# A change to a kernel

A Trainium2 kernel in raw Bass. Each change is traced through the code before it is run; then its result is given, and at the end why.

## The inputs

From the reference program:

~~~python
D_MODEL = 1024
BATCH = 1
SEQ = 512
DEPTH = 1
HEAD_DIM = 64
ATTN_SCALE = HEAD_DIM ** -0.5
SWA_Q_HEADS = 8
SWA_KV_HEADS = 2
SWA_GROUP = SWA_Q_HEADS // SWA_KV_HEADS
SWA_WINDOW = 128
SWA_BLOCK = 128
MOBA_HEADS = 8
MOBA_BLOCK = 256
MOBA_TOPK = 3
MOBA_Q_CHUNK = 32
NUM_BUCKETS = 32
MAX_EXACT = NUM_BUCKETS // 2
MAX_DISTANCE = 2048
N_ATTN_HEADS = SWA_Q_HEADS + MOBA_HEADS
SWA_Q_W = SWA_Q_HEADS * HEAD_DIM
SWA_KV_W = SWA_KV_HEADS * HEAD_DIM
MOBA_W = MOBA_HEADS * HEAD_DIM
N_BRANCHES = 2
IN_WIDTHS = (SWA_Q_W, SWA_KV_W, SWA_KV_W, MOBA_W, MOBA_W, MOBA_W, D_MODEL, D_MODEL)
IN_TOTAL = SWA_Q_W + 2 * SWA_KV_W + 3 * MOBA_W + N_BRANCHES * D_MODEL
D_FF = 4 * D_MODEL
N_MOD = 6
RMS_EPS = 1e-6
DEPTH_2 = 2
CHUNK = 64
N_A = DEPTH_2 // 2
N_B = DEPTH_2 - N_A
CONV_WIDTH = 3
N_HEADS = 16
HEAD_DIM_2 = D_MODEL // N_HEADS
D_FF_2 = -(-8 * D_MODEL // (3 * 256)) * 256
Q_BLOCK = 128
LN_EPS = 1e-5
DEEPNORM_ALPHA = (2.0 * DEPTH_2) ** 0.25
def setup_inputs(seed=0):
    out = dict(first_inputs(seed))
    for name, value in second_inputs(seed + 1).items():
        if name != "x":
            out[name + "_2"] = value
    return out
def setup_inputs(seed=0):
    import zlib
    import numpy as np
    out = dict(_drawn_inputs(seed))
    spreads = {}
    factors = {'norm1_g': 8.0,
     'norm2_g': 3.367,
     'attn_sinks': 64.0,
     'final_g': 2.922,
     'b_ada_2': 4.093,
     'w_ada_kv_2': 2.913,
     'b_ada_kv_2': 8.0,
     'w_k_2': 5.517,
     'w_f_2': 8.0,
     'b_f_2': 8.0,
     'attn_w_q_2': 5.52}
    for name, (base, spread) in spreads.items():
        noise = np.random.default_rng([zlib.crc32(name.encode()), seed]).standard_normal(out[name].shape)
        drawn = base * np.exp(spread * noise) if base else spread * noise
        out[name] = __import__('jax').numpy.asarray(drawn.astype(out[name].dtype))
    for name, factor in factors.items():
        out[name] = (out[name] * factor).astype(out[name].dtype)
    return out
~~~

## The kernel

This version passes the check below. Parts that the changes do not touch are left out, as marked.

~~~python
import math
from contextlib import ExitStack
import numpy as np
import concourse.bass as bass
from concourse import mybir
F = mybir.dt.float32
R = mybir.dt.float32r
ALU = mybir.AluOpType
ACT = mybir.ActivationFunctionType
P = 128
T = 512
D = 1024
KT = D // P
# ... lines 14 to 19 left out
NW = 2
NRAW = 2
# ... lines 22 to 26 left out
_n = 0
# ... lines 28 to 55 left out
class Signal:
    def __init__(self, sem):
        self.sem, self.n, self.at = sem, 0, {}
    def up(self, *event, by=1):
        self.n += by
        return self.also(*event, by=by)
    def also(self, *event, by=1):
        assert self.at.setdefault(event, self.n) == self.n, event
        return by
# ... lines 65 to 67 left out
    def wait_ge(self, signal, *event):
        if self.counting:
            return
        value = signal.at[event]
        if value > self.met.get(signal.sem.name, 0):
            self.met[signal.sem.name] = value
            self.eng.wait_ge(signal.sem, value)
class Counting:
    def step(self, *a, **k):
        return self
# ... lines 78 to 84 stand in the diff
def plan_b(w, c0):
    SLOTS.append(("B", w, 0, c0))
def plan_ffn2(l):
# ... lines 88 to 94 left out
        for hf in range(2):
# ... lines 96 to 123 left out
AT_FOX = len(SLOTS)
for _g in range(4):
    plan_b("w_k_2", 256 * _g)
    plan_b("w_v_2", 256 * _g)
AT_O = len(SLOTS)
# ... lines 129 to 135 stand in the diff
       "swa": ["v0", "v1", "+t0", "v2", "v3", "+t1"]}
LEAD = {"causal": [8, 8, 8, 9, 10, 11, 12, 12], "swa": [10, 11, 12, 12, 12, 13]}
# ... lines 138 to 143 left out
def job_units(job):
    kind, slot = job
# ... lines 146 to 176 left out
        for _ in range(n):
# ... lines 178 to 199 left out
    for n, kind in enumerate(kinds):
# ... lines 201 to 203 left out
        for at, step in enumerate(seq):
# ... lines 205 to 216 left out
    for _ in units:
# ... lines 218 to 230 left out
ADA = []
# ... lines 232 to 244 left out
ADA_SUMS, ADA_LOADS, ADA_REST, ADA_BUF = {}, {}, {}, {}
def stream_ada():
    nxt = ADA_STREAM
    for name, first, hold, end, rate, nbuf in ADA_PARTS:
# ... lines 249 to 266 left out
def build(nc, a, out_t, scratch):
    with ExitStack() as ctx:
        names = [0]
        def sb(stack, shape, dt):
            names[0] += 1
            return stack.enter_context(nc.sbuf_tensor(f"t{names[0]}", [P] + shape, dt))
        banks = ctx.enter_context(nc.psum_tensor("ps", [P, 8 * T], F))
        psum = [banks[:, T * i:T * (i + 1)] for i in range(8)]
        x_t = sb(ctx, [KT, T], F)
        raw = sb(ctx, [NRAW, 2048], F)
        WH = sb(ctx, [NW, 2048], R)
        WL = sb(ctx, [NW, 2048], R)
        H_t = sb(ctx, [2, KT, T], R)
        csb = [sb(ctx, [D], F) for _ in range(2)]
# ... lines 281 to 287 left out
        ada_mem, norm_mem = {}, {}
        def norm_memory(stack):
            m = [sb(stack, [T], F)[:, :] for _ in range(6)]
            return dict(acc=m[0], rs=m[1], sq=m[2:4], tm=m[4:6], s=m[4], dsum=m[5])
# ... lines 292 to 332 left out
        with ExitStack() as ph:
            Q2 = sb(ph, [16, T], R)
            with ExitStack() as inner:
                KVt = sb(inner, [12288], R)
                pt2 = sb(inner, [2, 1280], R)
                QF = [sb(inner, [T], R) for _ in range(2)]
# ... lines 339 to 348 stand in the diff
        def halves(t):
            return t[:, 0, :, :], t[:, 1, :, :]
# ... lines 351 to 357 left out
        X = [x_t[:, k, :] for k in range(KT)]
        HH = halves(H_t)
# ... lines 360 to 362 left out
        blocks = [slice(i * P, (i + 1) * P) for i in range(4)]
# ... lines 364 to 378 left out
        def v_view(b):
            return b[:, 4096:6144].rearrange("p (s t n) -> p s t n", s=2, t=4)
# ... lines 381 to 386 stand in the diff
            return vec[:, VCOL[name] + 8 * l:VCOL[name] + 8 * l + 8]
        def mcol(v, k):
            return mods[:, v * 8 + k:v * 8 + k + 1]
        def slot_view(t, n):
            kt, w = SHAPE[SLOTS[n][0]]
            return t[:, n % NW, :].rearrange("p (kt n) -> p kt n", kt=kt)
        V0, V1 = 6, 12
        def head1(h):
            if h < 8:
                t, g = h // 2, h // 4
                kv = KV1[0]
                return dict(kind="swa", sink=small[:, h:h + 1], q=Qa[:, h, :], qt=("qa", t),
# ... lines 399 to 401 left out
                            r0=64 * (h % 2), s0=64 * g, table=h, width=256)
# ... lines 403 to 438 left out
        def signals(text):
            return [Signal(ctx.enter_context(nc.semaphore(n))) for n in text.split()]
        mm, = signals("matmul_group_done")
        raw_in = signals("raw0_landed raw1_landed")
# ... lines 443 to 446 left out
        cst_in, vec_in, sink_in, bf_in, tab_in, hot_in, wf_in = signals(
            "consts_landed vecs_landed sinks_landed bf_landed table_landed hot_landed wf_landed")
        rows_out, skew_a, skew_b, keep_out, out_done = signals(
            "bias_rows_stored skew0_stored skew1_stored x_kept out_stored")
        keep_in = signals("x_back0 x_back1 x_back2 x_back3")
# ... lines 452 to 457 stand in the diff
        p_lo, p_sum, p_ew, p_x, p_zero, p_fox = signals(
# ... lines 459 to 465 stand in the diff
        def lows_of(name):
            return p_lo if name == "h1" else d_lo
        def slot_lo(on, n):
            on.wait_ge(w_lo_p if n in PIECED else w_lo_d, "slot", n)
# ... lines 470 to 476 left out
        def program_pe(pe, on):
            slot, freed = [0], {}
            def take(kind, w, r0, c0):
                n = slot[0]
                assert SLOTS[n] == (kind, w, r0, c0), (n, SLOTS[n], kind, w, r0, c0)
                slot[0] += 1
                return n
            def claim(b):
                for signal, event in freed.pop(b, ()):
                    on.wait_ge(signal, *event)
            def mm3(o, wh, wl, xh, xl, first, last):
                pe.matmul(o, wh, xh, start=first, stop=False)
                pe.matmul(o, wh, xl, start=False, stop=False)
                return pe.matmul(o, wl, xh, start=False, stop=last)
            def of_h(site):
                return lambda k: (HH[0][:, k, :], HH[1][:, k, :], [(lows_of(site), (site, k))])
            def highs_first(s, n, src, bset, name):
                hi, lo = slot_view(WH, n), slot_view(WL, n)
                for kt in range(4):
                    xh, xl, ready = src(kt)
# ... lines 497 to 507 left out
                ins.then_inc(mm.sem, mm.up("slot", n))
# ... lines 509 to 548 left out
                            ins.then_inc(mm.sem, mm.up("slot", n))
                        else:
                            mm.also("slot", n)
            def norm_shift(site, spare, signal, *event):
                claim(spare)
                on.wait_ge(signal, *event)
                pe.matmul(psum[spare][:, :], ones, X[0], start=True, stop=True).then_inc(mm.sem, mm.up(site, "shift"))
                freed[spare] = [(a_norm, (site, "shift"))]
# ... lines 557 to 577 left out
                    ins.then_inc(mm.sem, mm.up(site, "sums"))
                    claim(7)
                    pe.matmul(d[:, :], ones, m["dsum"], start=True, stop=True).then_inc(mm.sem, mm.up(site, "mean"))
# ... lines 581 to 592 left out
                    ins.then_inc(mm.sem, mm.up(site, "sums"))
# ... lines 594 to 600 left out
                ins.then_inc(mm.sem, mm.up(site, "rs"))
# ... lines 602 to 634 left out
                ins.then_inc(mm.sem, mm.up("turned", st, h, g))
# ... lines 636 to 650 left out
                pe.matmul(o, vl, ph, start=False, stop=j == 3, skip_group_check=True).then_inc(mm.sem, mm.up("sum", st, h, j))
# ... lines 652 to 794 left out
            def ffn2(l, site, AC, h, spare):
                def act_of(n):
                    return lambda k: (AC[n % 2][:, 0, k % 4, :], AC[n % 2][:, 1, k % 4, :], [(d_lo, ("act2", l, n, k % 4))])
                for f in range(5):
# ... lines 799 to 825 left out
                                    ins.then_inc(mm.sem, mm.up("dn", l, 4, i // 4, i % 4))
# ... lines 827 to 830 left out
                    gemm_a(f"gate{l}", 0, 512 * f, 2, of_h(h), 0, ("gt", l, n), lambda i, n=n: [(a_evac, ("gt", l, n, i))],
                           normed=None if f else h, mid=(lambda: norm_shift(site, spare, x_res, "dn", l, 4, 0)) if f == 4 else None)
# ... lines 833 to 850 left out
            for hf in range(2):
                gemm_a("attn_w_q_2", 0, 512 * hf, 2, lambda k: (hq[0][:, k, :], hq[1][:, k, :], [(d_lo, ("hq", k))]), hf,
                       ("q2", hf), lambda i, hf=hf: [(d_lo, ("q2", 4 * hf + i))], first=forget if hf else None,
                       normed=None if hf else "hq")
# ... lines 855 to 864 left out
            for g, banks in ((1, (0, 1)), (2, (2, 4)), (3, (6, 0))):
                n = take("B", "attn_w_o_2", 0, 256 * g)
                for i in range(2):
                    o_tile(n, 2 * g + i, range(8), banks[i])
                    if g == 1 and not i:
# ... lines 870 to 876 stand in the diff
        for g in range(4):
            kv_of[f"fk{g}"] = kv_of[f"fv{g}"] = KV2[g % 2]
        def kv_free(on, name):
            if name in ("k0", "v0"):
                on.wait_ge(mm, "sum", 1, 7, 3)
            elif name in ("fk0", "fv0"):
                on.wait_ge(mm, "end", "q")
            elif name in ("fk1", "fv1"):
                on.wait_ge(mm, "end", "q")
                on.wait_ge(d_fox, "sum rows")
            elif name in ("fk2", "fv2", "fk3", "fv3"):
                on.wait_ge(mm, "sum", 2, 4 * int(name[2]) - 5, 3)
# ... lines 889 to 916 left out
        def weights_turned(st, h, g, bank):
            kind = heads[st][h]["kind"]
            n, b0 = len(group_blocks(kind, g)) * P, TBASE[kind][TGROUPS[kind][g][0]]
            return psum[bank][:, 0:n], pts[st][:, 0, b0:b0 + n], pts[st][:, 1, b0:b0 + n]
        def turned_free(on, st, h, g):
            if h:
                last = {"causal": g, "swa": 2 * g + 1}[heads[st][h - 1]["kind"]]
                if last < 4:
                    on.wait_ge(mm, "sum", st, h - 1, last)
# ... lines 926 to 931 left out
        HALVES = {s: [(f"h{s[1]}", k) for k in range(KT)] for s in ("n1", "n2", "n3", "n4", "n6")}
        HALVES["n5"] = [("hq", k) for k in range(KT)] + [("h5", k) for k in range(KT)]
        HALVES_OF = {"hq": hq}
# ... lines 935 to 940 stand in the diff
        HIDDEN = {c: at for at, c in enumerate(chunks())}
        LAST_POOL = [5, 6, 7]
        LAST_ORDER = [0, 1, 5, 2, 6, 3, 4, 7]
        last_g, last_b = vec8("ln2_g_2", 1), vec8("ln2_b_2", 1)
        def program_act(act, on):
            slot = [0]
            def convert(n):
                on.wait_ge(raw_in[n % NRAW], "landed", n)
                if n >= NW:
                    on.wait_ge(mm, "slot", n - NW)
                act.activation(WH[:, n % NW, :], raw[:, n % NRAW, :], ACT.Copy).then_inc(w_hi.sem, w_hi.up("slot", n))
# ... lines 952 to 956 left out
                act.activation(WH[:, n % NW, s], raw[:, n % NRAW, s], ACT.Copy).then_inc(w_hi.sem, w_hi.up("slot", n, c))
            def take(count):
                for _ in range(count):
                    slot[0] += 1
                    if slot[0] < len(SLOTS) and slot[0] not in PIECED:
                        convert(slot[0])
            def square(site, k, signal, *event):
                m = norm_mem[site]
                if k == 5:
                    act.activation(cols[:, 4:5], rmse, ACT.Sqrt)
                on.wait_ge(signal, *event)
                if k >= 3:
                    on.wait_ge(d_norm, "acc", site, k - 2)
                dst = m["sq"][(k - 1) % 2] if k else m["acc"]
                act.activation(dst, X[k], ACT.Square).then_inc(a_norm.sem, a_norm.up(site, "sq", k))
# ... lines 972 to 981 left out
            def shift(site, spare):
                on.wait_ge(mm, site, "shift")
                act.activation(norm_mem[site]["s"], psum[spare][:, :], ACT.Copy, scale=8.0).then_inc(
                    a_norm.sem, a_norm.up(site, "shift"))
# ... lines 986 to 1024 left out
                    act.activation(sg_b[k], psum[bank][:, :], ACT.Copy).then_inc(a_evac.sem, a_evac.up("gate", k))
# ... lines 1026 to 1160 left out
                        a_norm.sem, a_norm.up("silu", 1))
# ... lines 1162 to 1202 left out
                            a_evac.sem, a_evac.up("gt", l, n, i))
# ... lines 1204 to 1209 left out
                            a_hi.sem, a_hi.up("act2", l, n, i))
# ... lines 1211 to 1277 left out
            for g in (2, 3):
                if g == 3:
                    take(1)
                for k in (2 * g, 2 * g + 1):
                    square("n6", k, x_res, "op", k)
# ... lines 1283 to 1290 stand in the diff
            on.wait_ge(vec_in, "landed")
            for k in LAST_ORDER[:-1]:
                if k in LAST_POOL:
                    on.wait_ge(p_x, "n7", "times", k)
                else:
                    on.wait_ge(d_norm, "n7", "times", k)
                act.activation(X[k], X[k], ACT.Identity, bias=last_b[:, k:k + 1], scale=last_g[:, k:k + 1]).then_inc(
                    a_norm.sem, a_norm.up("n7", "scaled", k))
        def program_dve(dve, on):
            slot = [0]
            def convert(n):
                on.wait_ge(w_hi, "slot", n)
                dve.tensor_tensor(WL[:, n % NW, :], raw[:, n % NRAW, :], WH[:, n % NW, :].bitcast(F), ALU.subtract).then_inc(
                    w_lo_d.sem, w_lo_d.up("slot", n))
# ... lines 1305 to 1315 left out
                ins.then_inc(d_ada.sem, d_ada.up("sum", j))
# ... lines 1317 to 1319 left out
            def take(count, sums=True):
                for _ in range(count):
                    n = slot[0]
                    slot[0] += 1
                    if n + 1 < len(SLOTS) and n + 1 not in PIECED:
                        convert(n + 1)
                    if sums:
                        sums_at(n)
            def silu(which, *parts):
                on.wait_ge(a_norm, "silu", which)
                w = D // len(parts)
                for i, b in enumerate(parts):
                    c = csb[which][:, w * i:w * (i + 1)]
                    ins = dve.tensor_tensor(c, c, b[:, 0:w], ALU.mult)
                ins.then_inc(d_ada.sem, d_ada.up("silu", which))
# ... lines 1335 to 1353 left out
            def residual(k, bank, gate, mod, event, *before):
                on.wait_ge(*before)
                on.wait_ge(d_cols, "mod", mod)
                on.wait_ge(mm, *event)
                return dve.scalar_tensor_tensor(out=X[k], in0=psum[bank][:, :], scalar=gate, in1=X[k], op0=ALU.mult,
                                                op1=ALU.add)
            def sum7(site, *event):
                d = norm_mem[site]["dsum"]
                on.wait_ge(x_res, *event)
                on.wait_ge(p_sum, "dsum", site, 6)
                dve.tensor_tensor(d, d, X[7], ALU.add).then_inc(d_norm.sem, d_norm.up("dsum", site))
            def add(site, k):
                m = norm_mem[site]
                on.wait_ge(a_norm, site, "sq", k)
                if k > 1:
                    on.wait_ge(d_norm, "acc", site, k - 1)
                dve.tensor_tensor(m["acc"], m["acc"], m["sq"][(k - 1) % 2], ALU.add).then_inc(
                    d_norm.sem, d_norm.up("acc", site, k))
            def shift(site, *before):
                on.wait_ge(a_norm, site, "shift")
                for k in range(KT):
                    on.wait_ge(*before[k])
                    dve.tensor_tensor(X[k], X[k], norm_mem[site]["s"], ALU.subtract).then_inc(
                        d_norm.sem, d_norm.up(site, "shifted", k))
# ... lines 1378 to 1413 left out
                        d_norm.sem, d_norm.up(site, "times", k))
# ... lines 1415 to 1420 left out
            def low_half(lo, src, hi, *event):
                on.wait_ge(a_hi, *event)
                dve.tensor_tensor(lo, src, hi.bitcast(F), ALU.subtract).then_inc(d_lo.sem, d_lo.up(*event))
# ... lines 1424 to 1467 left out
                    dve.tensor_tensor(sm, sm, es, ALU.add).then_inc(d_soft.sem, d_soft.up("total", st, h))
# ... lines 1469 to 1508 left out
            ins.then_inc(d_ada.sem, d_ada.up("silu", 0))
# ... lines 1510 to 1682 left out
                            d_evac.sem, d_evac.up("up", l, n, i))
# ... lines 1684 to 1692 left out
                        x_res.sem, x_res.up("dn", l, n, k))
# ... lines 1694 to 1759 left out
            dve.tensor_tensor_scan(fr, z2, z1, 0.0, ALU.mult, ALU.add).then_inc(d_fox.sem, d_fox.up("sums"))
            on.wait_ge(a_gate, "fhi")
            dve.tensor_tensor(z3, fr, fhi[0:32, :].bitcast(F), ALU.subtract).then_inc(d_fox.sem, d_fox.up("lo"))
# ... lines 1763 to 1782 left out
                         *((d_norm, "n6", "shifted", k) if k else (keep_in[0], "landed"))).then_inc(x_res.sem, x_res.up("op", k))
# ... lines 1784 to 1795 left out
                project(k, bank)
            sum7("n6", "op", 7)
            add("n6", 7)
# ... lines 1799 to 1805 stand in the diff
            on.wait_ge(mm, "n7", "mean")
            on.wait_ge(x_res, "dn", 1, 5, 7)
            for k in (0, 1, 2, 5):
                centre(k)
            on.wait_ge(a_norm, "n7", "rs")
            for k, ahead in ((0, 6), (1, 7), (2, 3), (3, 4), (4, None)):
                on.wait_ge(d_norm, "n7", "centred", k)
                dve.tensor_tensor(X[k], X[k], psum[5][:, :], ALU.mult).then_inc(d_norm.sem, d_norm.up("n7", "times", k))
                if ahead:
                    centre(ahead)
        def program_pool(pool, on):
# ... lines 1817 to 1822 left out
                    w_lo_p.sem, w_lo_p.up("slot", n, c))
                if c == 3:
                    w_lo_p.also("slot", n)
            def take(count):
                for _ in range(count):
                    n = slot[0]
                    slot[0] += 1
                    if AT_BRANCH <= n < AT_MLP:
                        for j in ADA_LOADS.get(n, ()):
                            ada_load(j)
# ... lines 1833 to 1839 left out
                    signal.sem, signal.up("landed", j, by=16))
            def total(site, k, signal, *event):
                d = norm_mem[site]["dsum"]
                on.wait_ge(signal, *event)
                if k:
                    on.wait_ge(p_sum, "dsum", site, k - 1)
                    pool.tensor_tensor(d, d, X[k], ALU.add).then_inc(p_sum.sem, p_sum.up("dsum", site, k))
                else:
                    pool.tensor_copy(d, X[k]).then_inc(p_sum.sem, p_sum.up("dsum", site, k))
# ... lines 1849 to 1931 left out
                wf_in.sem, wf_in.up("landed", by=16))
# ... lines 1933 to 1965 left out
            def ffn2(l, site):
                take(33)
                for k in range(7):
                    total(site, k, x_res, "dn", l, 5, k)
# ... lines 1970 to 1989 left out
                pool.tensor_tensor(z3, z3, z2, ALU.mult).then_inc(p_fox.sem, p_fox.up("times", n))
# ... lines 1991 to 1993 left out
            pool.tensor_tensor(z3, z3, e1, ALU.mult).then_inc(p_fox.sem, p_fox.up("gate"))
# ... lines 1995 to 1998 left out
            on.wait_ge(p_fox, "one")
            for r, one, gates in gate_places(KV2[0]):
                ins = pool.memset(one.bitcast(F), 1.0)
            ins.then_inc(p_fox.sem, p_fox.up("ones of BF"))
# ... lines 2003 to 2006 left out
            total("n6", 0, d_norm, "n6", "shifted", 0)
            for k in range(1, 7):
                total("n6", k, x_res, "op", k)
            for k in range(KT):
# ... lines 2011 to 2017 stand in the diff
                pool.tensor_tensor(X[k], X[k], norm_mem["n7"]["rs"], ALU.mult).then_inc(p_x.sem, p_x.up("n7", "times", k))
            k = LAST_POOL[-1]
            on.wait_ge(vec_in, "landed")
            on.wait_ge(p_x, "n7", "times", k)
            pool.tensor_scalar(X[k], X[k], last_g[:, k:k + 1], last_b[:, k:k + 1], ALU.mult, ALU.add).then_inc(
                p_x.sem, p_x.up("n7", "scaled", k))
        def program_sp(sp, on):
            slot = [0]
            def load(n):
                kind, w, r0, c0 = SLOTS[n]
                kt, nn = SHAPE[kind]
# ... lines 2029 to 2034 stand in the diff
            def ada_load(j):
                name, row = ADA[j][0], ADA[j][1]
                signal = ada_landed(j)
                part, i = ADA_BUF[j]
                before = [b for b in range(j) if ADA_BUF[b] == (part, i)]
                if before:
                    on.wait_ge(d_ada, "sum", before[-1])
                elif j == 7:
                    on.wait_ge(d_ada, "silu", 0)
                sp.dma_start(ada_buffer(j).rearrange("p (a k) -> p a k", a=2),
                             a[name][row:row + 256, :].rearrange("(a p) k -> p a k", p=P)).then_inc(
                    signal.sem, signal.up("landed", j, by=16))
# ... lines 2047 to 2061 left out
                    x_in[hf].sem, x_in[hf].up("landed", by=16))
# ... lines 2063 to 2085 left out
                    x_in[2 + hf].sem, x_in[2 + hf].up("landed", by=16))
# ... lines 2087 to 2102 left out
                    keep_in[j].sem, keep_in[j].up("landed", by=16))
# ... lines 2104 to 2173 left out
~~~

## The check

Each version is built for the chip and then run in the instruction-level simulator with its race detector on. The run must end, and the outputs must be finite and agree with the reference within bounds. A version can fail by a data race, a semaphore race, a deadlock, NaN or inf, wrong values, a read of memory that it has not written, or a refusal by the build. The simulator fills memory that was never written with NaN and refuses most reads of bytes that still belong to an earlier tile.

## Change 1, to the kernel above

~~~diff
--- before.py
+++ after.py
@@ -78,7 +78,7 @@
     matmul = transpose = activation = tensor_tensor = tensor_scalar = tensor_copy = step
     scalar_tensor_tensor = tensor_tensor_reduce = tensor_tensor_scan = reciprocal = memset = step
     dma_start = then_inc = step
-SHAPE = {"A": (4, 512), "B": (8, 256), "C": (2, 1024)}
+SHAPE = {"A": (4, 512), "B": (8, 256), "C": (2, 1024), "S": (8, 256)}
 SLOTS = []
 def plan_a(w, r0, c0, n):
     SLOTS.extend(("A", w, r0 + 512 * s, c0) for s in range(n))
@@ -129,7 +129,35 @@
 for _g in range(4):
     plan_b("attn_w_o_2", 256 * _g)
 AT_LAST = len(SLOTS)
-plan_ffn2(1)
+ROLE = {}
+def plan_role(kind, w, r0, c0, *role):
+    ROLE[len(SLOTS)] = role
+    SLOTS.append((kind, w, r0, c0))
+def plan_last():
+    for f in range(4):
+        for w, what in (("gate1", "gate"), ("up1", "up")):
+            for p in range(2):
+                if f:
+                    plan_role("S", w, 0, 512 * f + 256 * p, what, f, p)
+                else:
+                    plan_role("A", w, 512 * p, 0, what, f, p)
+        for hf in range(2):
+            plan_role("A", "down1", 512 * f, 512 * hf, "down", f, hf)
+    plan_role("S", "gate1", 0, 2560, "gate", 4, 0)
+    plan_role("S", "up1", 0, 2560, "up", 4, 0)
+    plan_role("S", "gate1", 0, 2048, "gate", 5, 0)
+    plan_role("C", "down1", 2560, 0, "down4", 4, 0)
+    plan_role("S", "gate1", 0, 2304, "gate", 5, 1)
+    for p in range(2):
+        plan_role("S", "up1", 0, 2048 + 256 * p, "up", 5, p)
+    for hf in range(2):
+        plan_role("A", "down1", 2048, 512 * hf, "down", 5, hf)
+plan_last()
+def in_products(n):
+    return n in ROLE and SLOTS[n][0] == "S"
+BEFORE = {}
+for _n in sorted(n for n in ROLE if in_products(n)):
+    BEFORE[_n] = max((m for m in BEFORE), default=None)
 PIECED = {0, 1} | set(range(4, 12)) | set(range(AT_FOX + 3, AT_O + 2)) | {
     s + 1 for s in (AT_MLP, AT_CONV, AT_FFN, AT_Q, AT_LAST)}
 SEQ = {"causal": ["v0", "t2", "v1", "t3", "+t0", "v2", "+t1", "v3"],
@@ -339,10 +367,21 @@
             with ExitStack() as top:
                 norm_mem["n6"] = norm_memory(top)
         with ExitStack() as ph:
-            norm_mem["n7"] = norm_memory(ph)
-            AC7 = [sb(ph, [2, 4, T], R) for _ in range(2)]
-            g7_b = [sb(ph, [T], F)[:, :] for _ in range(4)]
-            f7_b = [sb(ph, [T], F)[:, :] for _ in range(4)]
+            with ExitStack() as inner:
+                h6_all = sb(inner, [KT, T], F)
+            AC7 = sb(ph, [2, 4, T], R)
+            with ExitStack() as inner:
+                m = [sb(inner, [T], F)[:, :] for _ in range(5)]
+            TT = sb(ph, [2, 4, 4, 256], R)
+            with ExitStack() as inner:
+                T_f = sb(inner, [4, 4, 256], F)
+            SS = sb(ph, [2, 4, 512], R)
+            g7_b = sb(ph, [2, 1024], F)
+            u7_b = sb(ph, [2, 1024], F)
+            p1_b = sb(ph, [256], F)
+            u34_b = sb(ph, [512], F)
+            m.append(sb(ph, [T], F)[:, :])
+            norm_mem["n7"] = dict(acc=m[0], rs=m[1], sq=m[2:4], dsum=m[4], s=m[5])
         def ada_buffer(j):
             part, i = ADA_BUF[j]
             return ada_mem[part][i]
@@ -381,6 +420,31 @@
         def forget_cols(t):
             return t.rearrange("p (k a n) -> p k a n", k=KT, a=2)
         gate_cols = wfr[:, :].rearrange("p (k a n) -> p k a n", k=KT, a=1).broadcast_to([P, KT, 2, 16])
+        H6 = [h6_all[:, k, :] for k in range(KT)]
+        def quarters(rows):
+            return rows[:, 0:4, 0:256], rows[:, 4:8, 0:256], rows[:, 0:4, 256:512], rows[:, 4:8, 256:512]
+        def raw_block(t, n, kq, m):
+            return t[:, n % NW, :].rearrange("p (kt n) -> p kt n", kt=8)[:, 4 * kq:4 * kq + 4, P * m:P * m + P]
+        def raw_part(t, n, part):
+            v = t[:, n % NW, :].rearrange("p (kt n) -> p kt n", kt=8)
+            return v[:, 4:8, P:2 * P] if part else v[:, :, 0:P]
+        def sum_f(i):
+            return csb[i // 2][:, 512 * (i % 2):512 * (i % 2) + 512]
+        def sum_pair(s, pair):
+            return SS[:, s, 2 * pair:2 * pair + 2, :].rearrange("p a n -> p (a n)")
+        def region(b, i):
+            return banks[:, 4 * b * T + 256 * i:4 * b * T + 256 * i + 256]
+        def two_regions(b, i, j):
+            v = banks[:, 4 * b * T:4 * b * T + 4 * T].rearrange("p (r n) -> p r n", n=256)
+            return v[:, i:j + 1:j - i, :]
+        def doubled(t):
+            return t.rearrange("p (a n) -> p a n", a=1).broadcast_to([P, 2, 256])
+        def bank_set(n):
+            what, f, p = ROLE[n]
+            return int(what == "up") if f == 4 else p
+        def joined(n):
+            what, f, p = ROLE[n]
+            return (g7_b if what == "gate" else u7_b)[:, p, :]
         def mod8(v):
             return mods[:, 8 * v:8 * v + 8]
         def vec8(name, l=0):
@@ -452,6 +516,8 @@
         mask_in, = signals("mask_landed")
         bias_in = signals("bias0_landed bias1_landed")
         w_hi, w_lo_d, w_lo_p = signals("weight_hi weight_lo_by_dve weight_lo_by_pool")
+        p_sums, a_sums, d_sums, d_join, d_turn, a_turn = signals(
+            "pool_weight_sums act_sums_hi dve_sums_lo dve_products_joined dve_input_sums act_input_sums_hi")
         a_evac, a_hi, a_norm, a_exp, a_gate = signals("act_evacuated act_hi_half act_norm_step act_probabilities act_forget")
         d_cols, d_ada, d_lo, d_evac, x_res, d_norm, d_soft, d_fox = signals(
             "dve_columns dve_ada_sum dve_lo_half dve_evacuated residual_added dve_norm_step dve_softmax_step dve_forget")
@@ -459,7 +525,7 @@
             "pool_lo_half pool_norm_sum pool_elementwise pool_x_scaled pool_zeroed pool_forget")
         every = [mm, *raw_in, *ada_in["sp"], *ada_in["pool"], *ada_first, *c_in, *x_in, cst_in, vec_in, sink_in, bf_in, tab_in, hot_in,
                  wf_in, rows_out, skew_a, skew_b, keep_out, *keep_in, out_done, mask_in, *bias_in, w_hi, w_lo_d, w_lo_p, a_evac, a_hi, a_norm,
-                 a_exp, a_gate, d_cols, d_ada, d_lo, d_evac, x_res, d_norm, d_soft, d_fox, p_lo, p_sum, p_ew, p_x, p_zero, p_fox]
+                 a_exp, a_gate, d_cols, d_ada, d_lo, d_evac, x_res, d_norm, d_soft, d_fox, p_lo, p_sum, p_ew, p_x, p_zero, p_fox, p_sums, a_sums, d_sums, d_join, d_turn, a_turn]
         def ada_landed(j):
             part, i = ADA_BUF[j]
             return ada_first[i] if part == "start" else ada_in["pool" if part == "branch" else "sp"][i]
@@ -870,7 +936,87 @@
                         norm_shift("n6", 3, x_res, "op", 0)
             norm_finish("n6", True, d_norm, "times")
             at_end("pe", 7, mm)
-            ffn2(1, "n7", AC7, "h6", 7)
+            def seven_products(w, c0, before_last=None):
+                n = take("S", w, 0, c0)
+                b = bank_set(n)
+                hi, lo = slot_view(WH, n), slot_view(WL, n)
+                tops = [(HH[0][:, k, 0:256], HH[1][:, k, 0:256]) for k in range(KT)]
+                ends_ = [(HH[0][:, k, 256:512], HH[1][:, k, 256:512]) for k in range(KT)]
+                turned = [[(TT[:, 0, i, k, :], TT[:, 1, i, k, :]) for k in range(4)] for i in range(4)]
+                plain = [[(hi[:, k, blocks[m]], lo[:, k, blocks[m]]) for k in range(KT)] for m in range(2)]
+                sums = [[(SS[:, 0, i, blocks[k]], SS[:, 1, i, blocks[k]]) for k in range(4)] for i in range(4)]
+                def product(at, weights, inputs, name):
+                    o = region(b, at)
+                    for k in range(4):
+                        (wh, wl), (xh, xl) = weights[k], inputs[k]
+                        ins = mm3(o, wh, wl, xh, xl, k == 0, k == 3)
+                    ins.then_inc(mm.sem, mm.up("product", n, name))
+                on.wait_ge(w_lo_d, "raw", n, 0)
+                claim(4 * b)
+                product(0, plain[0][0:4], tops[0:4], 1)
+                product(1, plain[0][4:8], tops[4:8], 2)
+                on.wait_ge(w_lo_d, "raw", n, 1)
+                on.wait_ge(d_turn, "lo", 3)
+                claim(4 * b + 1)
+                product(3, plain[1][4:8], turned[3], 4)
+                mm.also("raw used", n)
+                on.wait_ge(d_sums, "pair", n, 0)
+                claim(4 * b + 2)
+                product(5, sums[0], turned[0], 5)
+                product(2, sums[1], turned[1], 6)
+                if before_last:
+                    before_last()
+                on.wait_ge(d_sums, "pair", n, 1)
+                product(4, sums[2], turned[2], 7)
+                claim(4 * b + 3)
+                product(6, sums[3], ends_[4:8], 3)
+                mm.also("slot", n)
+                freed[4 * b] = [(d_join, ("first", n))]
+                freed[4 * b + 1] = freed[4 * b + 2] = [(d_join, ("third", n))]
+                freed[4 * b + 3] = [(d_join, ("fourth", n))]
+            def hidden(k):
+                return AC7[:, 0, k % 4, :], AC7[:, 1, k % 4, :]
+            def ffn_last():
+                def down(f, orders):
+                    for hf in range(2):
+                        gemm_a("down1", 512 * f if f < 4 else 2048, 512 * hf, 1,
+                               lambda k: (*hidden(k), [(d_lo, ("act2", 1, f, k % 4))]), hf, ("dn", 1, f, hf),
+                               lambda i, hf=hf: [(x_res, ("dn", 1, f, 4 * hf + i))], orders[hf])
+                    mm.also("used", "act2", 1, f)
+                gemm_a("gate1", 0, 0, 2, of_h("h6"), 0, ("gt", 1, 0), lambda i: [(a_evac, ("gt", 1, 0, i))], normed="h6")
+                gemm_a("up1", 0, 0, 2, of_h("h6"), 1, ("up", 1, 0), lambda i: [(d_evac, ("up", 1, 0, i))])
+                down(0, "ki")
+                for f in range(1, 4):
+                    for w in ("gate1", "up1"):
+                        for p in range(2):
+                            seven_products(w, 512 * f + 256 * p)
+                    down(f, "ki")
+                seven_products("gate1", 2560)
+                seven_products("up1", 2560)
+                seven_products("gate1", 2048)
+                n = take("C", "down1", 2560, 0)
+                slot_lo(on, n)
+                hi, lo = slot_view(WH, n), slot_view(WL, n)
+                for hf in range(2):
+                    for kt in range(2):
+                        on.wait_ge(d_lo, "act2", 1, 4, kt)
+                        for i in range(4):
+                            bank = 4 * (1 - hf) + i
+                            if kt == 0:
+                                claim(bank)
+                            c = slice(512 * hf + i * P, 512 * hf + (i + 1) * P)
+                            ins = mm3(psum[bank][:, :], hi[:, kt, c], lo[:, kt, c], *hidden(kt), kt == 0, kt == 1)
+                            if kt == 1:
+                                ins.then_inc(mm.sem, mm.up("dn", 1, 4, hf, i))
+                                freed[bank] = [(x_res, ("dn", 1, 4, 4 * hf + i))]
+                mm.also("slot", n)
+                mm.also("used", "act2", 1, 4)
+                norm_shift("n7", 7, x_res, "dn", 1, 4, 0)
+                seven_products("gate1", 2304)
+                for p in range(2):
+                    seven_products("up1", 2048 + 256 * p)
+                down(5, "ki")
+            ffn_last()
             norm_finish("n7", True, d_norm, "times")
             at_end("pe", 8, mm)
         kv_of = {"k1": KV1[1], "v1": KV1[1], "k0": KV1[0], "v0": KV1[0]}
@@ -935,6 +1081,8 @@
         H_FREE = {"h2": "end of h1", "h3": "end of h2", "h4": "end of h3", "h5": "end of h4"}
         def norm_buffers(site):
             m = norm_mem[site]
+            if site == "n6":
+                return H6
             return list(m["sq"]) + ([] if site in ("n1", "n2") else [m["acc"]])
         def chunks():
             return [(n, i) for n in range(6) for i in range(2 if n == 4 else 4)]
@@ -1283,8 +1431,79 @@
             root("n6", True, lne)
             normed("n6", "h6", cA, cB, ("fold", "h6"))
             at_end("act", 7, a_hi)
+            def ffn_last():
+                def raw_hi(n, part):
+                    on.wait_ge(raw_in[n % NRAW], "landed", n)
+                    on.wait_ge(mm, "raw used" if in_products(n - NW) else "slot", n - NW)
+                    act.activation(raw_part(WH, n, part), raw_part(raw, n, part), ACT.Copy).then_inc(
+                        w_hi.sem, w_hi.up("raw", n, part))
+                def sums_hi(n, pair):
+                    on.wait_ge(p_sums, "pair", n, pair)
+                    if BEFORE[n] is None:
+                        on.wait_ge(d_turn, "lo", 3)
+                    else:
+                        on.wait_ge(mm, "product", BEFORE[n], (6, 3)[pair])
+                    act.activation(sum_pair(0, pair), csb[pair][:, :], ACT.Copy).then_inc(
+                        a_sums.sem, a_sums.up("pair", n, pair))
+                def silu(n):
+                    on.wait_ge(d_join, "fourth", n)
+                    act.activation(joined(n), joined(n), ACT.Silu).then_inc(a_evac.sem, a_evac.up("silu", n))
+                used = [None]
+                def hidden_hi(n):
+                    f, p = ROLE[n][1:]
+                    on.wait_ge(d_evac, "times", n)
+                    on.wait_ge(mm, "used", "act2", 1, f - 1)
+                    act.activation(AC7[:, 0, 2 * p:2 * p + 2, :].rearrange("p a n -> p (a n)"), joined(n), ACT.Copy).then_inc(
+                        a_hi.sem, a_hi.up("act2", 1, f, p))
+                for n in range(AT_LAST, len(SLOTS)):
+                    what, f, part = ROLE[n]
+                    behind = n - 1 if in_products(n - 1) else None
+                    after = n + 1 < len(SLOTS)
+                    if in_products(n):
+                        sums_hi(n, 1)
+                    elif behind and ROLE[behind][0] == "up":
+                        hidden_hi(behind)
+                    if after and in_products(n + 1):
+                        raw_hi(n + 1, 0)
+                    if behind:
+                        if ROLE[behind][0] == "gate":
+                            silu(behind)
+                        elif in_products(n):
+                            hidden_hi(behind)
+                    slot[0] += 1
+                    if after and in_products(n + 1):
+                        raw_hi(n + 1, 1)
+                    elif after and n + 1 not in PIECED:
+                        convert(n + 1)
+                    if in_products(n):
+                        on.wait_ge(mm, "product", n, 1)
+                        if BEFORE[n] is not None:
+                            on.wait_ge(d_join, "first", BEFORE[n])
+                        act.activation(p1_b[:, :], region(bank_set(n), 0), ACT.Copy).then_inc(
+                            a_evac.sem, a_evac.up("first product", n))
+                    if (what, f, part) == ("gate", 5, 1):
+                        shift("n7", 7)
+                    if after and in_products(n + 1):
+                        sums_hi(n + 1, 0)
+                    if (what, f, part) == ("gate", 0, 1):
+                        for i in range(4):
+                            on.wait_ge(mm, "gt", 1, 0, i)
+                            act.activation(g7_b[:, i // 2, T * (i % 2):T * (i % 2) + T], psum[i][:, :], ACT.Silu).then_inc(
+                                a_evac.sem, a_evac.up("gt", 1, 0, i))
+                        for i in (0, 2, 1, 3):
+                            on.wait_ge(d_turn, "sum", i)
+                            act.activation(TT[:, 0, i, :, :], T_f[:, i, :, :], ACT.Copy).then_inc(
+                                a_turn.sem, a_turn.up("hi", i))
+                    if (what, f, part) == ("up", 0, 1):
+                        for i in range(4):
+                            on.wait_ge(d_evac, "up", 1, 0, i)
+                            act.activation(AC7[:, 0, i, :], u7_b[:, i // 2, T * (i % 2):T * (i % 2) + T], ACT.Copy).then_inc(
+                                a_hi.sem, a_hi.up("act2", 1, 0, i))
+                    if (what, f) == ("down", 5):
+                        for k in range(4 * part, 4 * part + 4):
+                            square("n7", k, x_res, "dn", 1, 5, k)
             stage_end(on, 7, "pe", "dve", "pool")
-            ffn2(1, "n7", AC7, 7, g7_b, f7_b)
+            ffn_last()
             root("n7", True, lne)
             on.wait_ge(mm, "n7", "rs")
             act.activation(norm_mem["n7"]["rs"], psum[5][:, :], ACT.Copy).then_inc(a_norm.sem, a_norm.up("n7", "rs"))
@@ -1799,7 +2018,138 @@
             roots("n6", True)
             normed("n6", "h6", True, x_before=lambda k: (x_res, "op", k) if k else (d_norm, "n6", "shifted", 0))
             at_end("dve", 7, d_lo)
-            ffn2(1, "n7", AC7, f7_b, 96, "n6", lambda: None)
+            def ffn_last():
+                site = "n7"
+                def raw_lo(n, part):
+                    on.wait_ge(w_hi, "raw", n, part)
+                    dve.tensor_tensor(raw_part(WL, n, part), raw_part(raw, n, part), raw_part(WH, n, part).bitcast(F),
+                                      ALU.subtract).then_inc(w_lo_d.sem, w_lo_d.up("raw", n, part))
+                    if part:
+                        w_lo_d.also("slot", n)
+                def sums_lo(n, pair):
+                    on.wait_ge(a_sums, "pair", n, pair)
+                    dve.tensor_tensor(sum_pair(1, pair), csb[pair][:, :], sum_pair(0, pair).bitcast(F), ALU.subtract).then_inc(
+                        d_sums.sem, d_sums.up("pair", n, pair))
+                def first(n):
+                    on.wait_ge(a_evac, "first product", n)
+                    on.wait_ge(mm, "product", n, 6)
+                    f, p = ROLE[n][1:]
+                    if ROLE[n][0] == "up" and f > 1:
+                        on.wait_ge(a_hi, "act2", 1, *((f - 1, p) if (f, p) != (5, 1) else (3, 1)))
+                    elif ROLE[n][0] == "up":
+                        on.wait_ge(a_hi, "act2", 1, 0, 2 * p + 1)
+                    dve.tensor_tensor(joined(n)[:, 0:512].rearrange("p (a n) -> p a n", a=2), doubled(p1_b[:, :]),
+                                      two_regions(bank_set(n), 1, 2), ALU.add).then_inc(d_join.sem, d_join.up("first", n))
+                def second(n):
+                    on.wait_ge(mm, "product", n, 7)
+                    on.wait_ge(d_join, "first", n)
+                    dve.tensor_tensor(u34_b[:, :].rearrange("p (a n) -> p a n", a=2), doubled(joined(n)[:, 256:512]),
+                                      two_regions(bank_set(n), 4, 5), ALU.add).then_inc(d_join.sem, d_join.up("second", n))
+                def third(n):
+                    on.wait_ge(d_join, "second", n)
+                    dve.tensor_tensor(joined(n)[:, 512:1024].rearrange("p (a n) -> p a n", a=2), doubled(u34_b[:, 0:256]),
+                                      two_regions(bank_set(n), 3, 5), ALU.add).then_inc(d_join.sem, d_join.up("third", n))
+                def fourth(n):
+                    on.wait_ge(mm, "product", n, 3)
+                    dve.tensor_tensor(joined(n)[:, 256:512], u34_b[:, 256:512], region(bank_set(n), 6), ALU.add).then_inc(
+                        d_join.sem, d_join.up("fourth", n))
+                def times_gate(n):
+                    f, p = ROLE[n][1:]
+                    on.wait_ge(d_join, "fourth", n)
+                    on.wait_ge(a_evac, "silu", n - (1 if f == 4 else 2 if f < 4 or p else 3))
+                    dve.tensor_tensor(joined(n), joined(n), g7_b[:, p, :], ALU.mult).then_inc(
+                        d_evac.sem, d_evac.up("times", n))
+                def hidden_lo(n):
+                    f, p = ROLE[n][1:]
+                    on.wait_ge(a_hi, "act2", 1, f, p)
+                    dve.tensor_tensor(AC7[:, 1, 2 * p:2 * p + 2, :].rearrange("p a n -> p (a n)"), joined(n),
+                                      AC7[:, 0, 2 * p:2 * p + 2, :].rearrange("p a n -> p (a n)").bitcast(F),
+                                      ALU.subtract).then_inc(d_lo.sem, d_lo.up("act2", 1, f, 2 * p))
+                    d_lo.also("act2", 1, f, 2 * p + 1)
+                def input_sums():
+                    b11, b21, b12, b22 = quarters(h6_all)
+                    for i, x, y, done in ((0, b12, b11, None), (2, b22, b12, None), (1, b22, T_f[:, 0, :, :], 0),
+                                          (3, b21, T_f[:, 1, :, :], 1)):
+                        if done is not None:
+                            on.wait_ge(d_turn, "sum", done)
+                        dve.tensor_tensor(T_f[:, i, :, :], x, y, ALU.subtract).then_inc(d_turn.sem, d_turn.up("sum", i))
+                def down(f, k, bank):
+                    if f == 0:
+                        last = (p_x, "n6", k)
+                    elif f == 5:
+                        last = (d_norm, site, "shifted", k)
+                    else:
+                        last = (x_res, "dn", 1, f - 1, k)
+                    residual(k, bank, mcol(V1 + 5, k), 96, ("dn", 1, f, k // 4, k % 4), *last).then_inc(
+                        x_res.sem, x_res.up("dn", 1, f, k))
+                def shifts(*ks):
+                    on.wait_ge(a_norm, site, "shift")
+                    for k in ks:
+                        on.wait_ge(x_res, "dn", 1, 4, k)
+                        dve.tensor_tensor(X[k], X[k], norm_mem[site]["s"], ALU.subtract).then_inc(
+                            d_norm.sem, d_norm.up(site, "shifted", k))
+                for n in range(AT_LAST, len(SLOTS)):
+                    what, f, part = ROLE[n]
+                    behind = n - 1 if in_products(n - 1) else None
+                    raised = behind and ROLE[behind][0] == "up"
+                    after = n + 1 < len(SLOTS)
+                    if behind:
+                        fourth(behind)
+                    if raised:
+                        times_gate(behind)
+                    if in_products(n):
+                        sums_lo(n, 1)
+                    elif raised:
+                        hidden_lo(behind)
+                    if after and in_products(n + 1):
+                        raw_lo(n + 1, 0)
+                    if raised and in_products(n):
+                        hidden_lo(behind)
+                    slot[0] += 1
+                    if after and in_products(n + 1):
+                        raw_lo(n + 1, 1)
+                    elif after and n + 1 not in PIECED:
+                        convert(n + 1)
+                    if (what, f, part) == ("gate", 5, 1):
+                        shifts(0, 1, 2, 3)
+                    if (what, f, part) == ("up", 5, 0):
+                        shifts(4, 5, 6, 7)
+                    if (what, f, part) == ("gate", 0, 1):
+                        input_sums()
+                    if (what, f, part) == ("up", 0, 0):
+                        for i in (0, 2, 1, 3):
+                            on.wait_ge(a_turn, "hi", i)
+                            dve.tensor_tensor(TT[:, 1, i, :, :], T_f[:, i, :, :], TT[:, 0, i, :, :].bitcast(F),
+                                              ALU.subtract).then_inc(d_turn.sem, d_turn.up("lo", i))
+                    if in_products(n):
+                        first(n)
+                    if after and in_products(n + 1):
+                        sums_lo(n + 1, 0)
+                    if in_products(n):
+                        second(n)
+                        third(n)
+                    if (what, f, part) == ("up", 0, 1):
+                        for i in range(4):
+                            b = u7_b[:, i // 2, T * (i % 2):T * (i % 2) + T]
+                            on.wait_ge(a_evac, "gt", 1, 0, i)
+                            on.wait_ge(mm, "up", 1, 0, i)
+                            dve.tensor_tensor(b, psum[4 + i][:, :], g7_b[:, i // 2, T * (i % 2):T * (i % 2) + T],
+                                              ALU.mult).then_inc(d_evac.sem, d_evac.up("up", 1, 0, i))
+                            low_half(AC7[:, 1, i, :], b, AC7[:, 0, i, :], "act2", 1, 0, i)
+                    if what == "down4":
+                        for k in range(KT):
+                            down(4, k, 4 * (1 - k // 4) + k % 4)
+                    if what == "down":
+                        for k in range(4 * part, 4 * part + 4):
+                            if f == 5 and k == 7:
+                                add(site, 6)
+                            down(f, k, k)
+                            if f == 5 and 2 <= k < 7:
+                                add(site, k - 1)
+                sum7(site, "dn", 1, 5, 7)
+                add(site, 7)
+                roots(site, True)
+            ffn_last()
             def centre(k):
                 dve.tensor_tensor(X[k], X[k], psum[7][:, :], ALU.subtract).then_inc(
                     d_norm.sem, d_norm.up("n7", "centred", k))
@@ -2011,7 +2361,28 @@
                 next_piece(k)
                 rescale("n6", "h6", k, cC, cD)
             at_end("pool", 7, p_x)
-            ffn2(1, "n7")
+            def weight_sums(n):
+                a21, a22, a11, a12 = (raw_block(raw, n, kq, m) for kq, m in ((0, 1), (1, 1), (0, 0), (1, 0)))
+                s = [sum_f(i).rearrange("p (k n) -> p k n", k=4) for i in range(4)]
+                on.wait_ge(raw_in[n % NRAW], "landed", n)
+                if BEFORE[n] is None:
+                    on.wait_ge(d_ada, "sum", len(ADA) - 1)
+                else:
+                    on.wait_ge(d_sums, "pair", BEFORE[n], 0)
+                pool.tensor_tensor(s[0], a21, a22, ALU.add).then_inc(p_sums.sem, p_sums.up("sum", n, 0))
+                on.wait_ge(p_sums, "sum", n, 0)
+                pool.tensor_tensor(s[1], s[0], a11, ALU.subtract).then_inc(p_sums.sem, p_sums.up("pair", n, 0))
+                if BEFORE[n] is not None:
+                    on.wait_ge(d_sums, "pair", BEFORE[n], 1)
+                pool.tensor_tensor(s[2], a11, a21, ALU.subtract).then_inc(p_sums.sem, p_sums.up("sum", n, 2))
+                on.wait_ge(p_sums, "pair", n, 0)
+                pool.tensor_tensor(s[3], a12, s[1], ALU.subtract).then_inc(p_sums.sem, p_sums.up("pair", n, 1))
+            slot[0] = len(SLOTS)
+            for n in range(AT_LAST, len(SLOTS)):
+                if in_products(n):
+                    weight_sums(n)
+            for k in range(7):
+                total("n7", k, x_res, "dn", 1, 5, k)
             on.wait_ge(a_norm, "n7", "rs")
             for k in LAST_POOL:
                 on.wait_ge(d_norm, "n7", "centred", k)
@@ -2029,6 +2400,8 @@
                 signal = raw_in[n % NRAW]
                 if n >= NRAW:
                     on.wait_ge(w_lo_p if n - NRAW in PIECED else w_lo_d, "slot", n - NRAW)
+                    if in_products(n - NRAW):
+                        on.wait_ge(p_sums, "pair", n - NRAW, 1)
                 sp.dma_start(raw[:, n % NRAW, :].rearrange("p (kt n) -> p kt n", kt=kt),
                              a[w][r0:r0 + kt * P, c0:c0 + nn].rearrange("(kt p) n -> p kt n", p=P)).then_inc(
                     signal.sem, signal.up("landed", n, by=16))
~~~

### Trace

1. Hunks, in order.
- `SHAPE["S"]`: 8 row blocks by 256 columns.
- `plan_last`, `ROLE`, `BEFORE`: 33 slots from AT_LAST, offsets 0..32.
- Memory: `h6_all`, `AC7`, `TT`, `T_f`, `SS`, `g7_b`, `u7_b`, `p1_b`, `u34_b`, and a new n7 norm dict, with overlays.
- Views: quarters, raw parts, 256-column PSUM regions, `csb` as sum buffers.
- Six signals, appended to `every`.
- PE: `seven_products`, `ffn_last`.
- `norm_buffers("n6")` returns H6.
- ACT, DVE and Pool: new last stage.
- SP: extra wait on `p_sums`.

2. Slots. Offsets 0-5 are A slots for f=0. Offsets 6-9, 12-15 and 18-21 are S, each group followed by two downs. Then 24 gate(4,0), 25 up(4,0), 26 gate(5,0), 27 C, 28 gate(5,1), 29-30 up(5), 31-32 down. PE takes the same order. `BEFORE` evaluates its maximum before inserting: BEFORE[6]=None, BEFORE[12]=9, BEFORE[28]=26.

3. Are the algebra and signs right? Pool makes S1=a21+a22, S2=S1-a11, S3=a11-a21, S4=a12-S2. DVE makes T1=b12-b11, T3=b22-b12, T2=b22-T1, and `b21 - T_f[1]`, which is minus T4. Regions 0..6 hold P1, P2, P6, -P4, P7, P5, P3. `first` gives P1+P2 and U2=P1+P6; `second` gives U2+P7 and U2+P5; `third` gives U3-P4 and U3+P5; `fourth` adds P3. These are the four output quarters, so the values are right. The slices 1:3:1, 4:6:1 and 3:6:2 select the named regions.

4. Memory overlays, in bytes from the phase base. `h6_all` and `AC7` are both 0-16384. The n7 acc, rs, sq and dsum are 16384-26624, under `TT` at 16384-49152. `T_f` and `SS` are both 49152-65536. g7 and u7 reach 81920, then come 1024, 2048 and 2048, ending at 87040. The previous phase holds Q2 32768 + KVt 49152 + pt2 10240 + QF 4096 = 96256, so the new phase stays below it.

5. Who orders the overlays? ACT writes AC7 only after `d_evac "up",1,0,i`, issued by DVE after `input_sums` has read `h6_all`. SS is first written after `d_turn "lo", 3`, the last read of `T_f`. acc and dsum are written after `x_res dn,1,5,0`, which needs a down-5 product behind every TT product on PE. H6 lies over Q2, whose readers precede the completed n6 statistics as far as printed; the normed body is left out.

6. Weight buffers. Slot 8 overwrites slot 6's WH after `mm "raw used", 6`, raised by the third product issued, the last to read WH or WL. SS pair 0 is rewritten after product name 6 and pair 1 after name 3, the last reader of each. Pool rewrites csb after `d_sums` of the same pair; the first use waits for the last ADA sum. SP reloads raw after both DVE's `slot` and Pool's `pair, 1`. The raw handoff is covered.

7. Joined buffers. `times_gate` looks back n-2 for 8 (silu 6), n-1 for 25 (24), n-3 for 29 (26) and n-2 for 30 (28), all right. `first` on an up slot waits for the last hidden copy: 8 for (0,1), 14 for (1,0), 25 for (3,0), 29 for (4,0), 30 for (3,1). `p1_b` is rewritten after `d_join "first", BEFORE[n]`. `fourth` reads u34 after DVE has already met `second` in `third`.

8. Could there be a cycle? At offset 5, ACT waits for slot 4, whose banks 0-3 come free from the gate copies; DVE can then convert the raw halves, join sums pair 0 and run down 4..7. At 7, ACT's `sums_hi(7,1)` needs product 3 of 6, which needs `sums_lo(6,1)`, placed early in DVE's trip 6. At 28, region 6 claims bank 7 freed by `a_norm n7 shift`; ACT reaches it after product 1 of 28, which precedes the claim. At 31-32, square 3 needs acc 1 and add 6 needs square 6, both reachable. No cycle appears.

9. Operand legality. Each joining add has one SBUF input, possibly broadcast, and one PSUM input. Pool reads only SBUF. Matmul outputs are 256 columns inside one bank. Groups sharing a bank run one after another, so a `start` clearing the bank's bits touches only finished groups; the Trainium skill's PSUM page says that data stays.

10. PSUM banks between engines. DVE's `first` reads banks 4b and 4b+1 after product name 6, when PE has only banks 4b+2 and 4b+3 left to write. `second` and `third` run after name 7, with only 4b+3 left. `fourth` follows name 3. All four are separated.

11. ACT's copy: `on.wait_ge(mm, "product", n, 1)`, then a read of `region(bank_set(n), 0)`. Region 0 is columns 0-255 of bank 4b. PE meanwhile runs `product(0, ..., 1)` and at once `product(1, ..., 2)`. Region 1 is columns 256-511 of the same bank 4b. Does an earlier ACT wait imply product 2? For n=6, ACT's preceding waits are `p_sums pair 6,1`, `d_turn lo 3`, raw 7 landed and `mm slot 5`; all can be met before product 2 of 6. For n=7 they include product 3 of 6, raw used 6 and `d_join fourth 6`; none names a product of 7. Does PE wait for ACT between the two products? `claim(4 * b)` stands before both and nothing stands between them.

12. So PE's 12 matmuls into columns 256-511 and ACT's read of columns 0-255 of bank 4b, on the same 128 partitions, are unordered for every S slot. The Trainium skill's PSUM page says a TensorE write and a ScalarE read in one bank and quadrant collide even on disjoint columns, and asks for guarding by bank rather than by address. The bytes are disjoint, so a byte-level detector would see nothing; a bank-level one would.

13. Remaining places. down4 writes banks 4-7 then 0-3, and DVE reads `4 * (1 - k // 4) + k % 4`, a match. `shifts` follow x_res dn,4,k. The n7 dict loses `tm`; the hidden norm code may name it, which cannot be judged.

14. Weighing. Arithmetic, overlays, slot reuse and progress all close. The one open place is the early copy of P1 beside product 2 in one bank, first met at offset 6. The forecast is a PSUM bank conflict there. The doubt is whether the check works by bank; if it compares only bytes, the version would pass.

Verdict before the run: it fails with a data race (chance of passing: 45 in 100).

### Result

The version failed with a data race.

~~~text
PsumBankConflict: PSUM bank conflict (core 0): Activation READ(ps) and the earlier PE WRITE(ps) both use PSUM bank 0, partitions 0-31, and nothing orders them: the earlier instruction is PE instruction #7533 and engine Activation is only synchronized with PE instructions through #7521.
Prior Instruction I-9003 :  PE Matmult out=[dt.float32@ps_set+256:[[4096, 128], [1, 256]]] in=[dt.float32r@t5_set+3584:[[8192, 128], [1, 256]], dt.float32r@t4_set+1792:[[4096, 128], [1, 128]]] start_tensor_calc=False stop_tensor_calc=True tile_size=(128, 128) tile_position=(0, 0)  update:S[matmul_group_done]++1
Current Instruction I-13056 : ACT Activation wait:S[matmul_group_done]>=755 out=[dt.float32@t120_set:[[256, 128], [1, 256]]] in=[dt.float32@ps_set:[[4096, 128], [1, 256]], 0, 1, 0] func=ActivationFunctionType.Copy  update:S[act_evacuated]++1
~~~

## Trying a fix

Steps 11 and 12 found it. PE #7533, at `ps_set+256` in bank 0, ends product 2; Activation's copy into `t120_set` waits for 755, so through #7521, product 1's end, 12 matmuls earlier. The copy has to wait for product 2, the last write to bank 4b.

~~~diff
--- before.py
+++ after.py
@@ -1477,5 +1477,5 @@
                         convert(n + 1)
                     if in_products(n):
-                        on.wait_ge(mm, "product", n, 1)
+                        on.wait_ge(mm, "product", n, 2)
                         if BEFORE[n] is not None:
                             on.wait_ge(d_join, "first", BEFORE[n])
~~~

After product 2 PE leaves bank 4b until `d_join "first"`, which itself follows ACT's copy, so the bank is ordered in both directions for all S slots. Product 2 has no wait beyond those of product 1, so no cycle is added. The other joining reads are already separated by bank. What remains is a second fault behind this early one, in the overlays or in norm code left out; a pass is more likely. Chance of passing: 83 in 100.

The patched version passed the check.

The pass confirms that waiting for product 2 cures the fault and closes no cycle in the simulated run; the patched version was not run on a chip. An order between the copy and product 2 is needed for the bank, though not for the bytes copied. The wait for product 2 is one way to make it; a wait by PE for the copy before product 2 would order the two as well, but was not tried. It gives up the overlap of ACT's copy with product 2 and no part of the change. The forecast's "for all S slots" leans partly on `gemm_a`'s left-out claims where downs follow. No other place to mend shows.

## Why change 1 failed

The rule comes from the Trainium skill's PSUM page: accesses by two engines to one bank and quadrant need an order, whichever columns they touch. Before the change the printed `gemm_a` calls named one event per output tile, and a tile likely filled a whole bank, so its event stood for the bank's last write. `region` puts two products in a bank, and an event per product no longer does.

A chip would be harmed: the skill page reports a collision error for a TensorE write against a ScalarE read, disjoint columns included, with wrong data for colliding readers. This kernel on a chip: not run.

The trace in hindsight. Steps 11 and 12 decided it, and both hold. The doubt left in step 14, whether the check works by bank, is settled: the two accesses share no bytes and were still reported. The pass of the patched version supports step 8's finding of no cycle and the value work of step 3. Steps 5 and 13 touched left-out norm lines and said so; no fault showed there.

To carry over. When two products are placed in the halves of one PSUM bank, check that another engine's access to one half is ordered against every TensorE write to that bank and quadrant, before it or after it, and not just against the product in that half.
